# A change to a kernel

A Trainium2 kernel in raw Bass. Each change is traced through the code before it is run; then its result is given, and at the end why.

## The inputs

From the reference program:

~~~python
D_MODEL = 1024
BATCH = 1
SEQ = 512
DEPTH = 2
GRID_W = 64
N_MEM = 256
HEAD_DIM = 64
N_BRANCH = 4
BRANCH_WIDTH = D_MODEL // N_BRANCH
IN_WIDTH = 9 * BRANCH_WIDTH
RET_HEADS = BRANCH_WIDTH // HEAD_DIM
RET_CHUNK = 128
ROPE_THETA = 10000.0
POOL_WINDOWS = (2, 4, 8, 16)
POOL_GROUPS = len(POOL_WINDOWS)
POOL_GROUP_DIM = BRANCH_WIDTH // POOL_GROUPS
NA_HEADS = BRANCH_WIDTH // HEAD_DIM
NA_WIN_ROWS = 8
NA_WIN_COLS = 16
NA_QBLOCK_COLS = 16
NA_KBLOCK_COLS = 2 * NA_QBLOCK_COLS
MEM_HEADS = BRANCH_WIDTH // HEAD_DIM
FF_HIDDEN = -(-8 * D_MODEL // (3 * 256)) * 256
NEG_INF = -1e30
EPS = 1e-6
MEM_LEN = 256
NORM_EPS = 1e-6
BLOCK = 128
SWA_HEADS = 8
SWA_KV_HEADS = 2
SWA_WINDOW = 128
MLA_HEADS = 8
MLA_Q_RANK = 384
MLA_KV_RANK = 256
MLA_NOPE_DIM = 64
MLA_ROPE_DIM = 32
MLA_V_DIM = 64
A_Q = SWA_HEADS * HEAD_DIM
A_KV = SWA_KV_HEADS * HEAD_DIM
EVEN_IN = A_Q + 2 * A_KV + MLA_Q_RANK + MLA_KV_RANK + MLA_ROPE_DIM
DIL_HEADS = D_MODEL // HEAD_DIM
X_HEADS = 4
def setup_inputs(seed=0):
    out = dict(first_inputs(seed))
    for name, value in second_inputs(seed + 1).items():
        if name != "x":
            out[name + "_2"] = value
    return out
def setup_inputs(seed=0):
    import zlib
    import numpy as np
    out = dict(_drawn_inputs(seed))
    spreads = {}
    factors = {'norm_mem_g': 8.0,
     'ret_norm_g': 6.57,
     'pool_scale': 4.115,
     'na_q_norm_g': 8.0,
     'na_k_norm_g': 8.0,
     'na_rpb': 8.0,
     'mem_q_norm_g': 8.0,
     'mem_k_norm_g': 8.0,
     'norm_ffn_g': 2.91,
     'l0_mix_norm_2': 8.0,
     'l0_sinks_2': 64.0,
     'l0_q_norm_2': 8.0,
     'l0_kv_norm_2': 8.0,
     'l0_x_norm_2': 8.0,
     'l0_mem_norm_2': 8.0,
     'l0_ffn_norm_2': 8.0,
     'l1_mix_norm_2': 8.0,
     'l1_x_norm_2': 8.0,
     'l1_mem_norm_2': 8.0,
     'l1_ffn_norm_2': 25.116,
     'final_norm_2': 7.848}
    for name, (base, spread) in spreads.items():
        noise = np.random.default_rng([zlib.crc32(name.encode()), seed]).standard_normal(out[name].shape)
        drawn = base * np.exp(spread * noise) if base else spread * noise
        out[name] = __import__('jax').numpy.asarray(drawn.astype(out[name].dtype))
    for name, factor in factors.items():
        out[name] = (out[name] * factor).astype(out[name].dtype)
    return out
~~~

## The kernel

This version passes the check below. Parts that the changes do not touch are left out, as marked.

~~~python
from contextlib import ExitStack, contextmanager
import numpy as np
import concourse.bass as bass
from concourse import mybir
F32 = mybir.dt.float32
F32R = mybir.dt.float32r
I32 = mybir.dt.int32
ACT = mybir.ActivationFunctionType
ALU = mybir.AluOpType
AX_X = mybir.AxisListType.X
P = 128
D = 1024
S = 512
MEM = 256
HD = 64
KT = D // P
# ... lines 17 to 29 left out
RW, RA, RD = 4, 4, 2
RR = 2
COLS = {}
def _columns():
    at = 0
# ... lines 35 to 45 left out
NCOL = _columns()
# ... lines 47 to 54 left out
FRONT = [0, 1, 7, 4, 2, 3, 5, 8, 6, 9, 10, 12, 13, 15, 16, 17, 11, 19, 14, 18, 20, 21, 24, 25, 26, 27]
# ... lines 56 to 58 left out
LAYER = chunk_counts()[0]
# ... lines 60 to 64 left out
class Counts:
# ... lines 66 to 70 left out
    def take(self, name):
        i = self.n.get(name, 0)
        self.n[name] = i + 1
        return i
    def at(self, name, i):
        return i + 1 + CREDIT.get(name, 0) + self.loop.get(SAME.get(name, name), 0)
# ... lines 77 to 83 left out
    def repeat(self, eng, times, per):
        first = dict(self.n)
# ... lines 86 to 102 left out
        self.ins, self.order = ins, order
    def then_inc(self, sem, by):
        self.ins.then_inc(sem, by)
        self.order.last, self.order.item = sem, None
        self.order.count(sem)
# ... lines 108 to 110 left out
class InOrder:
# ... lines 112 to 120 left out
    def wait(self):
        if self.last and self.item is not None:
            self.eng.wait_ge(self.last, self.counts.bank(self.item)[1])
        elif self.last:
            c, name = self.counts, self.last.name
            self.eng.wait_ge(self.last, c.given[name] + CREDIT.get(name, 0) + c.loop.get(SAME.get(name, name), 0))
    def activation(self, *args, **kw):
        self.wait()
        return Signalled(self.scalar.activation(*args, **kw), self)
    def tensor_tensor(self, *args):
        self.wait()
        return Signalled(self.vector.tensor_tensor(*args), self)
    def tensor_scalar(self, *args):
        self.wait()
        return Signalled(self.vector.tensor_scalar(*args), self)
    def scalar_tensor_tensor(self, *args):
        self.wait()
        return Signalled(self.vector.scalar_tensor_tensor(*args), self)
    def tensor_copy(self, *args):
        self.wait()
        return Signalled(self.vector.tensor_copy(*args), self)
    def tensor_reduce(self, *args, **kw):
        self.wait()
        return Signalled(self.vector.tensor_reduce(*args, **kw), self)
    def tensor_tensor_reduce(self, *args):
        self.wait()
        return Signalled(self.vector.tensor_tensor_reduce(*args), self)
    def reciprocal(self, *args):
        self.wait()
        return Signalled(self.vector.reciprocal(*args), self)
    def memset(self, *args):
        self.wait()
        return Signalled(self.vector.memset(*args), self)
class Phase:
# ... lines 155 to 198 left out
    def prepare(self, p):
        return [(self, p, what) for what in self.pieces()]
# ... lines 201 to 212 left out
def front(mem, na):
# ... lines 214 to 233 left out
    return one_run((mem, na), beside)
# ... lines 235 to 291 left out
def schedule(ph, after=()):
    n = len(ph.tiles)
    total = ph.pairs * n
    for s in range(0, total + 4, 2):
        p, a = divmod(s, n)
        if s < total:
            if a == 0:
                todo = ph.prepare(p + 1) if p + 1 < ph.pairs else list(after)
# ... lines 300 to 303 left out
            if todo:
                for _ in range(share[a // 2]):
# ... lines 306 to 310 left out
def build(nc, dram):
    ctx = ExitStack()
    with ctx:
        def sb(name, shape, dt=F32):
            return ctx.enter_context(nc.sbuf_tensor(name, shape, dt))
        def sem(name):
            return ctx.enter_context(nc.semaphore(name))
        x = sb("x_res", [P, KT, S])
        h_hi, h_lo = sb("h_hi", [P, KT, S], F32R), sb("h_lo", [P, KT, S], F32R)
# ... lines 320 to 322 left out
        raw = sb("w_raw", [P, RR, 1024])
# ... lines 324 to 340 left out
        rope = sb("rope", [P, 4, S])
        mats = sb("mats", [P, 5, P])
        ident, blockones, ones, swap64, swap96 = (mats[:, k] for k in range(5))
        par = sb("par", [P, NCOL])
# ... lines 345 to 348 left out
        rm_a, rm_x = vbuf[:, 2048 - MEM:2048], rope[:, 2, 0:MEM]
# ... lines 350 to 356 left out
        mne_hi, mne_lo = (h[:, 0:4].rearrange("p a n -> p (a n)").rearrange("p (k n) -> p k n", n=MEM)
                          for h in (h_hi, h_lo))
# ... lines 359 to 363 left out
        head_mean = (tabs[:, :], rope[:, 2])
# ... lines 365 to 377 left out
        pd = [ctx.enter_context(nc.psum_tensor(f"pd{i}", [P, S], F32)) for i in range(RD)]
        po = [ctx.enter_context(nc.psum_tensor(f"po{i}", [P, S], F32)) for i in range(2)]
        loaded = [sem(f"chunk_loaded{j}") for j in range(RR)]
        rounded = sem("chunk_rounded")
# ... lines 382 to 388 stand in the diff
        pa_full = sem("pa_full")
        pa_done = [sem(f"pa_done{b}") for b in range(RA)]
        pd_full, pd_done = sem("pd_full"), sem("pd_done")
        sq_full, sq_used = sem("sq_full"), sem("sq_used")
# ... lines 393 to 398 left out
        t_full, hi_full, split_full = sem("t_full"), sem("hi_full"), sem("split_full")
# ... lines 400 to 414 left out
        acc_part = sem("acc_part")
# ... lines 416 to 423 left out
            eng.wait_ge(pa_done[b], count)
        def col(name, k=0):
            return par[:, COLS[name] + k:COLS[name] + k + 1]
# ... lines 427 to 435 stand in the diff
                sp.dma_start(raw[:, at % RR], dram["w"][row]).then_inc(loaded[at % RR], 16)
            def load_halves(at, row, half):
                sp.wait_ge(wsplit, at - RR + 1)
                part = dram["w"][row:row + 2, :, 512 * half:512 * half + 512].rearrange("a p n -> p a n")
                sp.dma_start(raw[:, at % RR].rearrange("p (a n) -> p a n", a=2), part).then_inc(loaded[at % RR], 16)
            def straight(first, last, ahead):
                if first % RR:
                    load(first, first + ahead)
                    first += 1
                if last % RR:
                    straight(first, last - 1, ahead)
                    return load(last - 1, last - 1 + ahead)
                with sp.Fori(first // RR, last // RR) as i:
                    for j in range(RR):
# ... lines 450 to 463 stand in the diff
                if isinstance(row, int):
                    load(begin + k, 2 * LAYER + row)
                else:
                    load_halves(begin + k, 2 * LAYER + row[0], row[1])
            straight(begin + len(SECOND), NLOADED, 2 * missing + 3)
        @block.gpsimd
        def _(pool):
            def split(i, j, first):
                pool.wait_ge(loaded[j % RR], (i * (RW // RR) + j // RR + 1) * 16)
                if not first:
                    pool.wait_ge(cdone, (i - 1) * RW + j + 1)
                pool.sem_inc(turn, 1)
                for at in (0, 512):
                    half = slice(at, at + 512)
                    ins = nc.gpsimd.tensor_scalar(w_hi[:, j, half], raw[:, j % RR, half], 1.0, 1.0, ALU.mult, ALU.mult)
                ins.then_inc(rounded, 1)
                pool.wait_ge(rounded, i * RW + j + 1)
                for at in range(0, 1024, 256):
# ... lines 482 to 487 stand in the diff
            with pool.Fori(1, NLOADED // RW) as i:
                for j in range(RW):
                    split(i, j, False)
            for j in range(NLOADED % RW):
                split(NLOADED // RW, j, False)
        @block.tensor
        def _(pe):
            n = Counts()
# ... lines 496 to 503 stand in the diff
                return pa[i % RA]
            def bank_d():
                i = n.take("pd_done")
                pe.wait_ge(pd_done, n.free("pd_done", i, RD))
                return pd[i % RD]
            def products(out, weights, acts, first=True, last=True, hold=None, waits=None):
                k_n = len(weights)
                for k in range(k_n):
# ... lines 512 to 516 left out
                    for e, (a, b) in enumerate(((wh, ah), (wh, al), (wl, ah))):
                        ins = mm(out, a, b, start=(first and k == 0 and e == 0),
# ... lines 519 to 523 left out
            H = (h_hi, h_lo)
            B = (b_hi, b_lo)
            MN = (mn_hi, mn_lo)
            EARLY = (mne_hi, mne_lo)
            def act_tile(src, k, cols=slice(None)):
                return src[0][:, k, cols], src[1][:, k, cols]
# ... lines 530 to 541 stand in the diff
            def square_sum(k_n, mat, width=S):
                bank = bank_a()
                for k in range(k_n):
                    i = n.take("sq_used")
                    pe.wait_ge(sq_full, n.at("sq_full", i))
                    mm(bank[:, 0:width], mat, sq[:, i % 2, 0:width], start=(k == 0), stop=(k == k_n - 1))\
# ... lines 548 to 553 left out
            def stream_norm(final=False):
                n.take("acc_used")
                bank = bank_a()
                split, summed = n.last("split_full"), n.last("acc_part")
                last = n.n["acc_part"] - 1
                squared = n.at("sx_full", last)
                def sum_up():
                    pe.wait_ge(acc_part, summed - 1)
                    mm(bank[:, :], ones, acc, start=True, stop=False)
                    pe.wait_ge(sx_full, squared)
                    mm(bank[:, :], ones, pair2[:, last % 2], start=False, stop=True).then_inc(acc_used, 1)
                if final:
                    sum_up()
                else:
                    n.late_split, n.sum_up = split, sum_up
            def rot(mat):
# ... lines 570 to 573 left out
                mm(bank[:, :], mat, qs[:, i], start=True, stop=True).then_inc(pd_full, 1)
# ... lines 575 to 584 left out
            def piece(ph, p, what):
                if what in ("Cq", "Ck"):
# ... lines 587 to 589 left out
                    elif ph.kind not in ("na", "mem"):
# ... lines 591 to 612 left out
                elif what == "Mn":
                    for _ in range(KT // 2):
# ... lines 615 to 618 left out
                elif what == "M":
                    bank = bank_a()
                    pe.wait_ge(latent_sq_full, 5 + KT)
                    for k in range(KT):
                        ins = mm(bank[:, 0:MEM], ones, mem_early[:, k], start=(k == 0), stop=(k == KT - 1))
# ... lines 624 to 646 left out
                elif what in ("Q", "V"):
# ... lines 648 to 650 left out
                    for k in range(k_n):
                        ins = mm(bank[:, :], ones, latent_sq[k], start=(k == 0), stop=(k == k_n - 1))
                    n.take("pa_full")
                    ins.then_inc(pa_full, 1)
                elif what in ("NQ", "NV"):
                    for _ in range(3 if what == "NQ" else 2):
# ... lines 657 to 680 left out
                elif what in ("Nq", "Nk"):
                    n.ready[ph.kind, p] = n.take("qk_full")
                    square_sum(1, blockones, MEM if (ph.kind, what) == ("mem", "Nk") else S)
                elif what == "Tv":
                    wait_read(pe, n, n.vt_item)
                    for first, last in ((0, 4), (4, 7)) if ph.kind == "na" else ((0, 4),):
                        bank = bank_a()
                        wide = HD if ph.kind == "na" else P
                        for g in range(first, last):
                            ins = nc.tensor.transpose(bank[:, (g - first) * P:(g - first) * P + P],
# ... lines 691 to 713 left out
            def run(steps):
                base, two = {}, []
                for what, ph, p, a in steps:
# ... lines 717 to 750 left out
                    elif what == "O":
# ... lines 752 to 766 left out
                        for dst, val, prob, k in order:
                            ins = mm(dst, val, prob, start=(k == 0), stop=(k == kn - 1))
# ... lines 769 to 774 left out
            def retention():
                item = {}
                for i in range(2 * ST + 1):
                    if i < 2 * ST:
# ... lines 779 to 781 left out
                        for j in range(2):
# ... lines 783 to 786 left out
                            mm(bank[:, :], kbuf[r, p, P * kt:P * kt + P], qbuf[r, p], start=True, stop=True)\
# ... lines 788 to 790 left out
                    if i >= 1:
# ... lines 792 to 795 left out
                        for j in range(2):
                            n.take("pv_done")
                            a = 512 * p + kt * P + HD * j
                            mm(po[p][HD * j:HD * j + HD, :], vbuf[:, a:a + HD], sm[:, 2 * ((i - 1) % 2) + j],
# ... lines 800 to 808 left out
            def pool_products():
                for m in range(2):
# ... lines 811 to 813 left out
                    for j in range(2):
                        r = slice(HD * j, HD * j + HD)
                        ins = mm(bank[r, :], poolw[r, m], qs[r, m], start=True, stop=True)
                    ins.then_inc(pool_out, 1)
                    n.take("split_full")
            def residual(src, k_n=KT, prepare=False, each=False):
                split = n.last("split_full")
                if not each:
                    pe.wait_ge(split_full, split - 1)
                per = {"cdone": 4, "pd_done": 4}
                if prepare:
                    per.update(split_full=4, acc_part=4)
                with n.repeat(pe, 2, per):
                    for m in range(4):
                        waits = (lambda k: pe.wait_ge(split_full, split - KT + 1 + k)) if each and m == 0 else None
                        linear(bank_d(), src, k_n, hold=lambda: pe.wait_ge(split_full, split), waits=waits)\
                            .then_inc(cdone, 1)
                        if prepare:
                            prepared()
            def ffn(last=False, memory_next=False):
                stream_norm()
                for number, g in enumerate(GROUPS):
# ... lines 836 to 853 left out
                    if ends and last:
                        for _ in range(KT):
# ... lines 856 to 880 left out
            def memory(ph):
# ... lines 882 to 885 left out
                split = n.last("split_full")
                item = {}
                n.cross_items.clear()
                for what, m in steps:
# ... lines 890 to 892 left out
                    if (what, m) == ("V", 0):
                        pe.wait_ge(split_full, split)
# ... lines 895 to 902 left out
                            ins = nc.tensor.transpose(bank[:, P * i:P * i + P], work[:, 4 + m % 2, P * i:P * i + P],
                                                      ident)
                        ins.then_inc(pa_full, 1)
                    else:
# ... lines 907 to 912 stand in the diff
                for k in range(KT):
                    ins = mm(bank[:, 0:MEM], ones, mem_sq[:, k], start=(k == 0), stop=(k == KT - 1))
                n.take("pa_full")
                ins.then_inc(pa_full, 1)
            for k in range(KT):
                prepared()
            for l in range(2):
                stream_norm()
                for m in range(KT):
                    n.take("split_full")
# ... lines 923 to 928 stand in the diff
                run(front(mem, na))
                retention()
                gates()
                residual((m_hi, m_lo), prepare=True, each=True)
# ... lines 933 to 945 left out
            def half_residual():
                split = n.last("split_full")
                pe.wait_ge(split_full, split - 1)
                for c in range(4):
                    s = next_chunk()
                    for m in range(2):
                        ins = linear(bank_d(), B, 4, 4, slot=s, w_0=4 * m,
                                     hold=lambda: pe.wait_ge(split_full, split))
# ... lines 954 to 969 left out
            residual(B, prepare=True)
# ... lines 971 to 973 left out
        def _(act):
# ... lines 975 to 980 left out
            def full_a(by_chunk, sums=False):
# ... lines 982 to 984 left out
                elif sums:
                    for _ in range(sums):
# ... lines 987 to 1008 left out
            def hi(dst, src, scale=1.0):
                n.take("split_full")
                f(dst, src, ACT.Copy, scale=scale).then_inc(hi_full, 1)
            def hi_t(dst, width=S):
                g = n.take("t_full")
                act.wait_ge(t_full, n.at("t_full", g))
                hi(dst, t[:, g % 2, 0:width])
# ... lines 1016 to 1041 left out
            def prepare(m, name=None):
                i = n.take("acc_part")
                act.wait_ge(x_full, n.last("x_full"))
                if name:
                    hi(h_hi[:, m], x[:, m], col(name, m))
                act.wait_ge(acc_part, n.free("acc_part", i, 2))
                f(pair2[:, i % 2], x[:, m], ACT.Square).then_inc(sx_full, 1)
            def log_and_exp():
                nc.scalar.preload_act_table_set("natural_log_exp_and_others")
# ... lines 1051 to 1074 left out
            def piece(ph, p, what):
                if what in ("Cq", "Ck"):
# ... lines 1077 to 1079 left out
                    elif ph.kind in ("na", "mem"):
# ... lines 1081 to 1177 left out
            def run(steps):
                banks = 0
                for what, ph, p, a in steps:
# ... lines 1181 to 1191 left out
                    if what == "S":
# ... lines 1193 to 1196 left out
                        bare = ph.kind in ("mem", "cross")
                        src = pd[banks % RD][:, 0:kn * P] if bare else pr[:, g % 5, 0:kn * P]
# ... lines 1199 to 1201 left out
                        if ph.kind == "swa":
                            head = p + 4 * j
                            f(es[:, g % 4:g % 4 + 1], col("b0_sink", head), ACT.Exp, bias=nm[:, g % 4:g % 4 + 1])\
# ... lines 1205 to 1211 left out
                    elif what == "O":
                        o = n.take("pv_done")
                        if a == tiles - 1:
                            act.wait_ge(pv_done, n.at("pv_done", o))
                            if ph.kind == "na":
                                hi(by_column_group(b_hi[:, ph.out + p]),
                                   po[p % 2][:, :].rearrange("p (g r c) -> p g r c", r=ROWS, c=GC))
                            else:
                                hi(b_hi[:, ph.out + p], po[p % 2][:, :])
# ... lines 1221 to 1246 left out
            def silu_of_gates():
# ... lines 1248 to 1251 left out
                log_and_exp()
            def pool_parts(l):
                for m in range(2):
                    act.wait_ge(pool_out, 2 * l + m + 1)
                    hi(b_hi[:, 2 + m], pd[m][:, :], col(f"a{l}_pool", m))
            def residual(sums=False, name=None):
# ... lines 1258 to 1261 left out
                for m in range(KT):
                    n.take("cdone")
                    n.take("x_full")
                    prepare(m, name)
            def ffn(next_name=None, between=None):
                stream_norm()
                for number, g in enumerate(GROUPS):
# ... lines 1269 to 1283 left out
                    if ends:
                        log_and_exp()
                    residual(ends, next_name)
            def gates(l):
# ... lines 1288 to 1299 left out
                for m in range(KT):
# ... lines 1301 to 1307 left out
                    hi(m_hi[:, m], po[m % 2][:, :])
                n.z.clear()
                log_and_exp()
            def memory_norm(name):
                act.wait_ge(aux_in[6], 16 * n.n["mem_in"])
                for k in range(KT):
                    hi(mn_hi[:, k], mraw[:, k], col(name, k))
            def memory(ph, name):
                if ph.layer:
                    memory_norm(name)
# ... lines 1318 to 1325 left out
                    else:
                        not_here()
            def load(dst, src, s):
                act.dma_start(dst, src).then_inc(s, 16)
# ... lines 1330 to 1348 stand in the diff
                for k, one in enumerate(before_front(mem, na)):
                    if l == 0 and k == 2:
                        exact_root(rm_a, full_a(False), MEM, kept=mem_temps[0])
                    piece(*one)
                run(front(mem, na))
                load(count, dram["count"], aux_in[3])
                load(poolw, dram["poolw"][l], aux_in[1])
# ... lines 1356 to 1358 left out
                if l == 1:
                    load(rope[:, 3].bitcast(I32), dram["pos"].partition_broadcast(P), aux_in[4])
                residual(True, f"a{l}_ffn")
                if l == 0:
                    load_mem("mem")
                def sines(number):
                    if number < 2:
                        for k in (2 * number, 2 * number + 1):
                            act.wait_ge(ang_full, k + 1)
                            f(rope[:, k], mrg[:, k], ACT.Sin).then_inc(trig_full, 1)
# ... lines 1369 to 1374 left out
            load_mem("mem2", mem_early)
            load(band, dram["tabs"][:, 1024:1280], aux_in[7])
            load(tabs[:], dram["tabs"][:, 512:1024], aux_in[5])
# ... lines 1378 to 1387 left out
            def half_residual(name):
                n.n["cdone"] += 4
                for m in range(8):
                    n.take("x_full")
                    prepare(m, name)
            half_residual("b0_x")
            def cross_and_ffn(l):
                cross = Phase("cross", 4, 4, layer=l)
                memory(cross, f"b{l}_mem")
# ... lines 1397 to 1399 left out
            load(tabs[:], dram["tabs"][:, 0:512], aux_in[5])
# ... lines 1401 to 1403 left out
            load_mem("mem2")
# ... lines 1405 to 1407 left out
            for k in range(KT):
                act.wait_ge(t_full, n.at("t_full", n.take("t_full")))
                act.dma_start(dram["out"][k], mrg[:, k]).then_inc(out_in, 16)
            act.wait_ge(out_in, 16 * KT)
        @block.vector
        def _(dve):
# ... lines 1414 to 1429 left out
            def lo(dst, src, hi_tile):
                g = n.take("split_full")
                dve.wait_ge(hi_full, n.at("hi_full", g))
                v.tensor_tensor(dst, src, hi_tile.bitcast(F32), ALU.subtract).then_inc(split_full, 1)
# ... lines 1434 to 1452 left out
            def memory_norm(name):
                dve.wait_ge(aux_in[6], 16 * (n.take("mem_in") + 1))
                for k in range(KT):
                    g = n.take("split_full")
                    dve.wait_ge(hi_full, n.at("hi_full", g))
                    v.scalar_tensor_tensor(mn_lo[:, k], mraw[:, k], col(name, k), mn_hi[:, k].bitcast(F32), ALU.mult,
                                           ALU.subtract).then_inc(split_full, 1)
# ... lines 1460 to 1464 left out
            def stream_norm():
                i = n.take("pa_done")
                n.take("acc_used")
                wait_root()
                v.scalar_tensor_tensor(pair2[:, 0], pa[i % RA][:, :], -0.5 / D, pair2[:, 1], ALU.mult, ALU.mult)\
                    .release(pa_done, i)
# ... lines 1471 to 1482 stand in the diff
                dve.wait_ge(sx_full, n.at("sx_full", i))
                if m == KT - 2 and n.n.get("acc_used"):
                    dve.wait_ge(acc_used, n.last("acc_used"))
                v.tensor_tensor(acc if m == KT - 2 else po[0][:, :], po[0][:, :], pair2[:, i % 2], ALU.add)\
                    .then_inc(acc_part, 1)
# ... lines 1488 to 1505 left out
            def roped(out, rows, tables, width=S, with_root=True, parts=pair2):
# ... lines 1507 to 1509 left out
                v.tensor_tensor(parts[:, 0], qs[:, q], rope[:, tables], ALU.mult).then_inc(dc, 1)
                c = n.at("dc", n.take("dc"))
                i = full_d(False)
                v.tensor_tensor(parts[:, 1], pd[i % RD][:, :], rope[:, tables + 1], ALU.mult).then_inc(pd_done, 1)
# ... lines 1514 to 1521 left out
            def note_a(k=1, is_qs=False):
                for _ in range(k):
# ... lines 1524 to 1527 left out
            def head_normed(out, gain, width=S):
# ... lines 1529 to 1533 left out
                v.scalar_tensor_tensor(out, rope[:, 3, 0:width], 1.5, out, ALU.subtract, ALU.mult).then_inc(qk_full, 1)
            def better_root(i, g, width=S):
                v.scalar_tensor_tensor(rope[:, 3, 0:width], pa[i % RA][:, 0:width], HD * EPS, head_mean[g % 2][:, 0:width],
                                       ALU.add, ALU.mult).release(pa_done, i)
            def piece(ph, p, what):
                if what in ("Cq", "Ck"):
                    if ph.kind in ("na", "mem"):
# ... lines 1541 to 1557 left out
                elif what == "G":
                    l = n.take("rates")
                    dec = par[:, COLS[f"a{l}_decf"]:COLS[f"a{l}_decf"] + 8]
# ... lines 1561 to 1564 left out
                    chain(v.tensor_tensor(lg[:, 3, :], lg[:, 1, :], lg[:, 2, :], ALU.subtract))
# ... lines 1566 to 1568 left out
                elif what == "Cp":
                    for _ in range(2):
# ... lines 1571 to 1588 left out
                elif what == "Nk":
                    wide = MEM if ph.kind == "mem" else S
                    head_normed(kbuf[:, ph.k_slot(p, 0), 0:wide], ph.params["k"], wide)
                elif what == "Mn":
                    if p == 0:
                        dve.wait_ge(aux_in[6], 16 * (n.take("mem_in") + 1))
                    for k in range(4 * p, 4 * p + 4):
                        g = n.take("split_full")
                        dve.wait_ge(hi_full, n.at("hi_full", g))
                        v.scalar_tensor_tensor(mne_lo[:, k], mem_early[:, k], col("b0_mem", k),
                                               mne_hi[:, k].bitcast(F32), ALU.mult, ALU.subtract).then_inc(split_full, 1)
# ... lines 1600 to 1629 left out
                elif what in ("NQ", "NV"):
                    wait_root()
                    if what == "NQ":
                        tiles, r, up, out = range(3), latent_root[0], 4, (h_lo, h_hi)
# ... lines 1634 to 1726 left out
            def retention(l):
                first = n.n["pv_done"]
                dve.wait_ge(pv_done, n.at("pv_done", first - 1))
                for i in range(2 * ST + 1):
                    if i < 2 * ST:
# ... lines 1732 to 1735 left out
                        if i >= 2:
                            dve.wait_ge(pv_done, n.at("pv_done", first + 2 * (i - 2) + 1))
# ... lines 1738 to 1749 left out
            def beside_ret(l, what, p):
# ... lines 1751 to 1759 left out
                elif what == "E":
# ... lines 1761 to 1763 left out
                    chain(scaled(r, po[p][:, :], col(f"a{l}_ret", p), r))
                    better_root(n.squares[p], g)
                    chain(v.scalar_tensor_tensor(r, rope[:, 3], 1.5, r, ALU.subtract, ALU.mult))
# ... lines 1767 to 1771 left out
            def pool_steps(l):
# ... lines 1773 to 1778 left out
                for m in range(2):
# ... lines 1780 to 1796 left out
                    for rows, src in done:
                        yield v.tensor_tensor(qs[rows, m], src[rows, 16:16 + S], flat(m, 0, S, rows), ALU.subtract)
# ... lines 1799 to 1802 left out
            def pool_parts(l):
                for m in range(2):
# ... lines 1805 to 1807 left out
                    dve.wait_ge(hi_full, n.at("hi_full", g))
                    v.scalar_tensor_tensor(b_lo[:, 2 + m], pd[d % RD][:, :], col(f"a{l}_pool", m),
                                           b_hi[:, 2 + m].bitcast(F32), ALU.mult, ALU.subtract).then_inc(pd_done, 1)
# ... lines 1811 to 1814 left out
            def add_x(m, by_chunk=True):
# ... lines 1816 to 1819 left out
                v.tensor_tensor(xtile(m), xtile(m), pd[d % RD][:, :], ALU.add).then_inc(pd_done, 1)
# ... lines 1821 to 1823 left out
            def residual(name=None, split=True):
                if name:
                    clear_sum()
                    for m in range(KT):
                        add_x(m)
                        prepare(m, name, split)
# ... lines 1830 to 1834 left out
            def ffn(next_name, between=None, beside=None):
                stream_norm()
                for number, g in enumerate(GROUPS):
                    def up(j):
# ... lines 1839 to 1845 left out
                        v.tensor_tensor(t[:, tt % 2], pd[d % RD][:, :], sg[:, i % 4], ALU.mult).then_inc(pd_done, 1)
# ... lines 1847 to 1854 left out
                    if beside and number < 2:
                        steps = beside(number)
                        for j in range(g):
                            up(j)
                            for _ in range(3):
# ... lines 1860 to 1872 left out
            def gates(l):
# ... lines 1874 to 1879 left out
                for m in range(KT):
# ... lines 1881 to 1884 left out
                    for b in range(4):
                        d = full_d(b == 3)
                        v.tensor_tensor(gate[b] if b else merged, pd[d % RD][:, :], gate[b], ALU.mult)\
# ... lines 1888 to 1896 left out
            def memory(ph, name):
                if ph.layer:
                    memory_norm(name)
                stream_norm()
                for what, m in memory_steps(ph.pairs) if ph.layer else early_memory_steps():
# ... lines 1902 to 1904 left out
                        note_a()
                    elif what == "V":
                        of_memory(work[:, 4 + m % 2, 0:MEM], rm_x)
                    else:
# ... lines 1909 to 1915 stand in the diff
            dve.sem_inc(sq_used, 2)
            dve.sem_inc(qk_full, 2)
            dve.sem_inc(pv_done, 2)
            dve.sem_inc(acc_part, 2)
# ... lines 1920 to 1923 left out
            for l in range(2):
                chain(v.tensor_scalar(sgain[:, 2 * l:2 * l + 1], col(f"a{l}_naq"), 0.125, None, ALU.mult))
                chain(v.tensor_scalar(sgain[:, 2 * l + 1:2 * l + 2], col(f"a{l}_mq"), 0.125, None, ALU.mult))
            n.n["x_full"] = 8
            def angles(which):
# ... lines 1929 to 1933 left out
                if which == 0:
                    dve.wait_ge(aux_in[4], 16)
                    yield chain(v.tensor_copy(mrg[:, 4], rope[:, 3].bitcast(I32)))
                yield chain(v.tensor_scalar(mrg[:, 5], mrg[:, 4], col("inv64" if which == 0 else "inv96"), None, ALU.mult))
                for is_sin in range(2):
# ... lines 1939 to 1941 left out
                    yield chain(v.tensor_scalar(mrg[:, 6], mrg[:, 6], magic, None, ALU.subtract))
# ... lines 1943 to 1945 left out
                    yield chain(v.tensor_scalar(mrg[:, 7], mrg[:, 7], 0.0 if is_sin else float(np.pi / 2), 3.1415925,
                                                ALU.add, ALU.min))
                    yield v.tensor_scalar(mrg[:, 2 * which + is_sin], mrg[:, 7], -3.1415925, None, ALU.max)\
                        .then_inc(ang_full, 1)
# ... lines 1950 to 1960 stand in the diff
                for k, one in enumerate(before_front(mem, na)):
                    if l == 0 and k == 2:
                        note_a()
                        exact_root(rm_a, MEM, kept=mem_temps[0], step=mem_temps[1], end=rm_full)
                    piece(*one)
                run(front(mem, na))
# ... lines 1967 to 1979 left out
            chain(v.tensor_scalar(nsink[:, :], par[:, COLS["b0_sink"]:COLS["b0_sink"] + 8], -1.0, None, ALU.mult))
# ... lines 1981 to 1993 left out
            def half_residual(name):
                clear_sum()
                for m in range(8):
                    add_x(m, m % 2 == 1)
                    prepare(m, name)
            half_residual("b0_x")
            def cross_and_ffn(l):
                cross = Phase("cross", 4, 4, layer=l)
                memory(cross, f"b{l}_mem")
# ... lines 2003 to 2007 left out
            for k in range(2):
                chain(v.tensor_tensor(rope[:, k], rope[:, k], rx[:, :], ALU.mult))
# ... lines 2010 to 2014 left out
            for k in range(KT):
                n.take("t_full")
                scaled(mrg[:, k], x[:, k], col("final", k), rx[:, :]).then_inc(t_full, 1)
# ... lines 2018 to 2026 left out
    out, at = [], 0
# ... lines 2028 to 2036 left out
def _stream(a):
    zero = np.zeros((P, 1024), np.float32)
    out = []
    for l in range(2):
        rq, rk, rv, rg, pv, nq, nk, nv, mq = (_chunks(w) for w in np.split(a["w_in"][l], 9, axis=1))
        mk, mv = (_chunks(w) for w in np.split(a["w_mem_kv"][l], 2, axis=1))
# ... lines 2043 to 2053 left out
    def cross(l):
        k, v = np.split(a[f"l{l}_w_xkv_2"], 2, axis=1)
# ... lines 2056 to 2082 left out
    wq, wk, wv = np.split(a["l1_w_qkv_2"], 3, axis=1)
# ... lines 2084 to 2089 left out
def _params(a):
    par = np.zeros((P, NCOL), np.float32)
    def put(name, g):
        g = g.reshape(-1, P).T
        par[:, COLS[name]:COLS[name] + g.shape[1]] = g
    for l in range(2):
        for name, key in (("mix", "norm_mix_g"), ("mem", "norm_mem_g"), ("ffn", "norm_ffn_g"), ("ret", "ret_norm_g"),
                          ("pool", "pool_scale")):
            put(f"a{l}_{name}", a[key][l])
        for name, key in (("naq", "na_q_norm_g"), ("nak", "na_k_norm_g"), ("mq", "mem_q_norm_g"),
                          ("mk", "mem_k_norm_g")):
            put(f"a{l}_{name}", np.concatenate([a[key][l]] * 2))
        for name, key in (("decf", "ret_decay_fwd"), ("decb", "ret_decay_bwd")):
            c = COLS[f"a{l}_{name}"]
            par[:, c:c + 4] = a[key][l][None]
        for name, key in (("mix", "mix_norm"), ("x", "x_norm"), ("mem", "mem_norm"), ("ffn", "ffn_norm")):
            put(f"b{l}_{name}", a[f"l{l}_{key}_2"])
    put("b0_qn", a["l0_q_norm_2"])
    put("b0_kvn", a["l0_kv_norm_2"])
    par[:, COLS["b0_sink"]:COLS["b0_sink"] + 8] = a["l0_sinks_2"][None]
    put("final", a["final_norm_2"])
    row = np.arange(P)
    inv = (np.float32(THETA) ** (-np.arange(32, dtype=np.float32) / np.float32(32))).astype(np.float32)
    par[:, COLS["inv64"]] = inv[row % 32] * np.where(row % HD < 32, -1, 1)
# ... lines 2114 to 2116 left out
def _tables():
# ... lines 2118 to 2128 left out
    mats = np.zeros((P, 5, P), np.float32)
# ... lines 2130 to 2137 left out
    rope = np.stack([np.cos(ang), np.sin(ang) * np.where(r % HD < 32, -1, 1)[:, None]], axis=1).astype(np.float32)
# ... lines 2139 to 2144 left out
def _na_bias(rpb):
# ... lines 2146 to 2149 left out
    for b in range(4):
# ... lines 2151 to 2154 left out
        row = kr[None] - qr[:, None] + 7
# ... lines 2156 to 2158 left out
def kernel(**inputs):
# ... lines 2160 to 2162 left out
    tabs, delta, mats, rope1, cnt = _tables()
# ... lines 2164 to 2173 left out
    dram = {k: nc.dram_tensor(f"in_{k}", v.shape, mybir.dt.from_np(v.dtype), kind="ExternalInput").ap()
            for k, v in arrays.items()}
    dram["out"] = nc.dram_tensor("out_y", (KT, P, S), F32, kind="ExternalOutput").ap()
# ... lines 2177 to 2180 left out
~~~

## The check

Each version is built for the chip and then run in the instruction-level simulator with its race detector on. The run must end, and the outputs must be finite and agree with the reference within bounds. A version can fail by a data race, a semaphore race, a deadlock, NaN or inf, wrong values, a read of memory that it has not written, or a refusal by the build. The simulator fills memory that was never written with NaN and refuses most reads of bytes that still belong to an earlier tile. The race detector takes semaphore waits and drains, with what follows from them, as order. Queue order serves between TensorE's matmuls and transposes, except in the row-tile case below; on another engine it does not order a compute instruction's write after an earlier compute instruction's read, whatever the distance. It also counts as data races, when nothing orders them, two engines on one PSUM bank and 32-partition quadrant, reads included; two matmuls from different row tiles of one tiling mode into one bank and quadrant; and two Pool instructions in which different Q7 cores both read or both write the same 16 partitions, the cores being counted from each operand's start partition. A wait on an engine's compute instruction covers its earlier compute instructions. Most reads of SBUF or PSUM bytes last written under another tensor's name are refused, padding included.

## Change 1, to the kernel above

~~~diff
--- before.py
+++ after.py
@@ -382,7 +382,8 @@
         turn = sem("pool_turn")
         wsplit = sem("wsplit")
         cdone = sem("cdone")
-        const_in = sem("const_in")
+        const_in, mats_in = sem("const_in"), sem("mats_in")
+        first_part = sem("first_chunk_part")
         x_in = [sem(f"x_in{k}") for k in range(KT)]
         rope_in = sem("rope_in")
         aux_in = [sem(f"aux_in{j}") for j in range(8)]
@@ -427,9 +428,6 @@
         @block.sync
         def _(sp):
             sp.dma_start(par[:], dram["par"]).then_inc(const_in, 16)
-            sp.dma_start(mats[:], dram["mats"]).then_inc(const_in, 16)
-            for k in range(KT):
-                sp.dma_start(x[:, k], dram["x"][:, k]).then_inc(x_in[k], 16)
             def load(at, row):
                 if at >= RR:
                     sp.wait_ge(wsplit, at - RR + 1)
@@ -450,14 +448,20 @@
                         sp.wait_ge(wsplit, (i - 1) * RR + j + 1)
                         sp.dma_start(raw[:, j], dram["w"][bass.ds(i * RR + j + ahead, 1)].rearrange("a p n -> (a p) n"))\
                           .then_inc(loaded[j], 16)
+            load(0, FRONT[0])
+            for k in range(KT):
+                if k == KT // 2:
+                    load(1, FRONT[1])
+                sp.dma_start(x[:, k], dram["x"][:, k]).then_inc(x_in[k], 16)
+            sp.dma_start(mats[:], dram["mats"]).then_inc(mats_in, 16)
+            sp.dma_start(rope[:, 0:2], dram["rope1"]).then_inc(rope_in, 16)
             n_front = len(FRONT)
             missing = 24 + 5 * KT - n_front
             for l in range(2):
                 begin = l * (LAYER - missing)
                 for k, row in enumerate(FRONT):
-                    load(begin + k, l * LAYER + row)
-                    if l == 0 and k == 1:
-                        sp.dma_start(rope[:, 0:2], dram["rope1"]).then_inc(rope_in, 16)
+                    if l or k >= RR:
+                        load(begin + k, l * LAYER + row)
                 straight(begin + n_front, (l + 1) * (LAYER - missing), (l + 1) * missing)
             begin = 2 * (LAYER - missing)
             for k, row in enumerate(SECOND):
@@ -482,6 +486,8 @@
                     part = slice(at, at + 256)
                     ins = nc.gpsimd.tensor_tensor(w_lo[:, j, part], raw[:, j % RR, part], w_hi[:, j, part].bitcast(F32),
                                                   ALU.subtract)
+                    if first and j == 0 and at < 768:
+                        ins.then_inc(first_part, 1)
                 ins.then_inc(wsplit, 1)
             for j in range(RW):
                 split(0, j, True)
@@ -496,8 +502,12 @@
             mm = nc.tensor.matmul
             def next_chunk():
                 c = n.take("cdone")
-                pe.wait_ge(wsplit, n.at("wsplit", c))
+                if c:
+                    pe.wait_ge(wsplit, n.at("wsplit", c))
                 return c % RW
+            def wait_first_chunk(k):
+                if k % 2 == 0:
+                    pe.wait_ge(*((first_part, k // 2 + 1) if k < 6 else (wsplit, 1)))
             def bank_a():
                 i = n.take("pa_done")
                 wait_read(pe, n, i - RA)
@@ -530,12 +540,15 @@
             def linear(bank, src=H, k_n=KT, k_0=0, width=S, slot=None, w_0=0, hold=None, waits=None):
                 s = next_chunk() if slot is None else slot
                 split, n.late_split = n.late_split, None
+                starts = n.n["cdone"] == 1
                 if split:
                     def waits(k):
+                        if starts:
+                            wait_first_chunk(k)
                         pe.wait_ge(split_full, split - (k_n - 1 - k))
                 ins = products(bank[:, 0:width], [w_tile(s, w_0 + k) for k in range(k_n)],
                                [act_tile(src, k_0 + k) for k in range(k_n)], hold=hold, waits=waits)
-                if split:
+                if split and not starts:
                     n.sum_up()
                 return ins
             n.late_split = None
@@ -907,6 +920,8 @@
                         linear(bank_a(), MN, width=MEM).then_inc(cdone, 1)
                         n.cross_items = n.cross_items[-7:] + [n.n["pa_done"] - 1]
             pe.wait_ge(set_up, 1)
+            for _ in range(12):
+                mm(pd[0][:, 0:P], par[:, 0:P], par[:, 0:P], start=True, stop=True)
             def first_memory_root():
                 bank = bank_a()
                 pe.wait_ge(mem_sq_full, KT)
@@ -923,6 +938,8 @@
                 mem, na = Phase("mem", 2, 6), Phase("na", 2, 4)
                 for k, one in enumerate(before_front(mem, na)):
                     if l == 0 and k == 2:
+                        pe.wait_ge(mats_in, 16)
+                        n.sum_up()
                         first_memory_root()
                     piece(*one)
                 assert n.n.get("pd_done", 0) % RD == 0
@@ -1330,19 +1347,25 @@
             def load_mem(name, to=mraw):
                 n.take("mem_in")
                 load(to, dram[name], aux_in[6])
+            log_and_exp()
             act.wait_ge(set_up, 1)
             n.n["x_full"] = 8
-            load_mem("mem")
-            log_and_exp()
             for k in range(KT):
                 act.wait_ge(x_in[k], 16)
-                prepare(k, "a0_mix")
+                hi(h_hi[:, k], x[:, k], col("a0_mix", k))
+                if k == KT // 2:
+                    load_mem("mem")
+            for k in range(KT):
+                prepare(k)
             act.wait_ge(aux_in[6], 16)
             for k in range(KT):
                 f(mem_sq[:, k], mraw[:, k], ACT.Square).then_inc(mem_sq_full, 1)
             for l in range(2):
-                memory_norm(f"a{l}_mem")
+                if l:
+                    memory_norm(f"a{l}_mem")
                 stream_norm()
+                if l == 0:
+                    memory_norm(f"a{l}_mem")
                 act.wait_ge(split_full, n.last("split_full"))
                 load(nabias[:], dram["nabias"][l], aux_in[0])
                 mem, na = Phase("mem", 2, 6), Phase("na", 2, 4)
@@ -1471,12 +1494,14 @@
                 chain(v.scalar_tensor_tensor(rx[:, :], pair2[:, 0], 1.5, rx[:, :], ALU.add, ALU.mult))
             def clear_sum():
                 chain(v.memset(po[0][:, :], D * EPS / P))
-            def prepare(m, name, split=True):
+            def remainder(m, name):
+                g = n.take("split_full")
+                dve.wait_ge(hi_full, n.at("hi_full", g))
+                v.scalar_tensor_tensor(h_lo[:, m], x[:, m], col(name, m), h_hi[:, m].bitcast(F32), ALU.mult,
+                                       ALU.subtract).then_inc(split_full, 1)
+            def prepare(m, name=None, split=True):
                 if split:
-                    g = n.take("split_full")
-                    dve.wait_ge(hi_full, n.at("hi_full", g))
-                    v.scalar_tensor_tensor(h_lo[:, m], x[:, m], col(name, m), h_hi[:, m].bitcast(F32), ALU.mult,
-                                           ALU.subtract).then_inc(split_full, 1)
+                    remainder(m, name)
                 i = n.take("acc_part")
                 if m == KT - 1:
                     return v.give(acc_part)
@@ -1909,7 +1934,7 @@
                         of_memory(kbuf[:, m, 0:MEM], rm_x)
             chain(v.memset(epst[:, 0:1], EPS))
             chain(v.memset(epst[:, 1:2], 1.0))
-            dve.wait_ge(const_in, 16 * 2)
+            dve.wait_ge(const_in, 16)
             for b in range(RA):
                 dve.sem_inc(pa_done[b], 1)
             dve.sem_inc(pd_done, RD)
@@ -1950,11 +1975,16 @@
             clear_sum()
             for k in range(KT):
                 dve.wait_ge(x_in[k], 16)
-                prepare(k, "a0_mix")
-            dve.wait_ge(rope_in, 16)
+                remainder(k, "a0_mix")
+            for k in range(KT):
+                prepare(k, split=False)
             for l in range(2):
-                memory_norm(f"a{l}_mem")
+                if l:
+                    memory_norm(f"a{l}_mem")
                 stream_norm()
+                if l == 0:
+                    memory_norm(f"a{l}_mem")
+                    dve.wait_ge(rope_in, 16)
                 mem = Phase("mem", 2, 6, {"q": sgain[:, 2 * l + 1:2 * l + 2], "k": col(f"a{l}_mk")})
                 na = Phase("na", 2, 4, {"q": sgain[:, 2 * l:2 * l + 1], "k": col(f"a{l}_nak")}, l)
                 n.pool, n.pool_item = pool_steps(l), []
~~~

### Trace

1. The diff, hunk by hunk:
   - Semaphores `mats_in` and `first_part` are added, and `const_in` now counts `par` only.
   - SP: order becomes par, chunk 0, x[0..3], chunk 1, x[4..7], `mats`, `rope[:, 0:2]`. The FRONT loop skips k < RR at l = 0.
   - Pool: the first chunk's w_lo quarters 0..2 increment `first_part`.
   - PE: `next_chunk` skips the wait for c = 0, and `wait_first_chunk` is added. `linear` delays `sum_up` for the first chunk. Twelve matmuls go into `pd[0]`. `mats_in` wait and `sum_up` come at k = 2.
   - ACT: table preload moves before `set_up`, the eight `hi` come before the eight squares, `load_mem("mem")` sits after k = 4, and `memory_norm` follows `stream_norm` at l = 0.
   - DVE: `remainder` is split out of `prepare`, `const_in` waits for 16, and `memory_norm` and `rope_in` follow `stream_norm`.

2. SP loads. Is a chunk loaded twice or dropped? `load(0, FRONT[0])` and `load(1, FRONT[1])` go to slots 0 and 1, each raising `loaded[...]` to 16. The loop at l = 0 resumes at k = 2 with `wsplit` 2 - 2 + 1 = 1, then k = 3 with 2. The last, k = 61, waits for 60. At l = 1 all 62 are loaded. The stream is unchanged.

3. Pool counts. For `split(0, 0, True)`, `at` = 0, 256 and 512 give `first_part` 1, 2, 3, and 768 gives `wsplit` 1. No instruction gets two increments. PE's trips: k = 0 waits for 1 (columns 0..255), k = 2 for 2, k = 4 for 3, k = 6 for `wsplit` 1. Odd k uses the second tile of the same quarter. Is w_hi also covered? Pool executes `pool.wait_ge(rounded, 1)` after both w_hi halves and before any w_lo quarter, so each count covers w_hi whole. Both semaphores have one incrementing engine.

4. Could chunk 0 be read with no wait? `next_chunk` skips only for c = 0, and `starts` is true when `cdone` has just become 1. `split` is set by the preceding `stream_norm`, so `waits` is redefined and calls `wait_first_chunk(k)`. The lines in `products` that call it are left out. Its existing use waits for individual h_lo tiles through the same parameter. The second chunk has c = 1 and waits for `wsplit` 2.

5. Warm-up operands. Is `par[:, 0:P]` inside `par`? The printed names give for each a-layer 8+8+8+2+2+4+4+4 = 40 columns, hence 80, and each b-layer 32, hence 64. That is already 144, above 128. All of `par` arrives by one DMA, DVE waits for `const_in` 16, and PE waits for `set_up`. Output is 128 fp32 columns in one bank. `pd[0]`'s later writers are PE matmuls in queue order, and its readers wait on later PE increments. DVE's running sum is in `po[0]`, another bank.

6. Who reads `mats` without the old wait? `ones`, `blockones`, `swap64` and `ident` are PE operands. The delayed `sum_up` and `first_memory_root` both follow `pe.wait_ge(mats_in, 16)`. Pieces 0 and 1 precede it. A "Cq"/"Ck" projection uses only weights and h; an "Nq" there would use `blockones`. The list in `before_front` is left out.

7. Does the delayed sum create a cycle? ACT's `stream_norm` waits for the sum, DVE's waits for the root, and the memory splits 9..16 follow on both. So PE's pieces 0 and 1 must need neither them nor evacuated banks. `split` for H is 8, raised by the eight `remainder` calls before any of this. If a piece before k = 2 read MN, it would need 16 and hang. However, memory's root is formed by DVE only at k == 2, and memory's projection is scaled by that root, so such a projection naturally belongs at or after k = 2. FRONT's opening 0, 1, 7 also fits two H projections. The exact pieces remain unseen.

8. Bank credit in the same window. The sum takes pa item 0 and, if each piece takes one bank, the projections take 1 and 2 and the memory root takes item 3. With RA = 4 no release is needed before `sum_up`. In fact `sum_up` runs before `first_memory_root` asks for its bank, so one more item would also fit. If pd were used instead, RD = 2 holds two items. No cycle follows from the expected pieces.

9. ACT and DVE counts. `hi` number k gives `hi_full` k + 1 and `remainder(k)` waits for the same. `remainder` also waits for `x_in[k]`. Then ACT squares i = 0, 1 freely by the two credits of `acc_part`, and square i = 2 waits for DVE's sum 0. DVE's `prepare(k, split=False)` waits for `sx_full`. At i = 6 the sum goes to `acc`, and i = 7 is only given and left in `pair2[:, 1]` for PE. ACT's squares have no DVE dependency other than these sums, and DVE's remainders need only the earlier `hi` calls, so neither blocks the other.

10. Is `pair2` overwritten before the late `sum_up` reads it? DVE's stream update follows `wait_root()`, whose root comes from the sum's bank. The last sum matmul carries `acc_used`, so its completion covers the read of `pair2[:, 1]`. The closure's `summed`, `last` and `squared` were taken at `stream_norm`, so moving the call leaves its thresholds intact.

11. Memory input. `load_mem` starts after hi 4. ACT then waits for `aux_in[6]` 16 before `mem_sq`, and DVE's `memory_norm` waits for 16. Both engines moved it together, so splits 9..16 still match. The `nabias` load still waits for `split_full` 16. Writes to `mn_hi` come later than before relative to `mem_sq`, which had no PE wait between them previously; the layout lines are left out.

12. Rope and tables. DVE waits for `rope_in` before building the phases and processing pieces, while `stream_norm` uses `pair2`, `rx` and pa. The early preload takes no tensor on its printed line. DVE's in-order helper now meets `acc_part` as last signal before `stream_norm`, the same transition as after a prepared residual.

13. Weighing. Counts, first reads and partial chunk waits all close. The riskiest access is the late `sum_up` of `ones`, `acc` and `pair2`, closed by `mats_in` together with its own `acc_part` and `sx_full` waits. What stays open is whether the unseen pieces 0 and 1 are plain H projections; otherwise a deadlock would come first. The forecast is a pass.

Verdict before the run: it passes the check (chance of passing: 77 in 100).

### Result

The version failed with a semaphore race.

~~~text
SemaphoreRace: PE (I-694) waits for semaphore $161 acc_part >= 9, which can be met by DVE (I-19124) (incremented it to 3), DVE (I-19127) (incremented it to 4), DVE (I-19130) (incremented it to 5), DVE (I-19133) (incremented it to 6), DVE (I-19136) (incremented it to 7), DVE (I-19139) (incremented it to 8), DVE (I-19142) (incremented it to 9) and also by DVE (I-19124) (incremented it to 3), DVE (I-19127) (incremented it to 4), DVE (I-19130) (incremented it to 5), DVE (I-19133) (incremented it to 6), DVE (I-19136) (incremented it to 7), DVE (I-19139) (incremented it to 8), DVE (I-19143) (incremented it to 10): on hardware the wait may pass after either.
~~~

## Trying a fix

PE's wait is `pe.wait_ge(acc_part, summed - 1)` in `sum_up`: two credits plus seven DVE sums make 9, and the eighth item, `v.give(acc_part)`, makes 10. I-19124 to I-19142 are those sums, from 3 to 9; I-19143 is the gift. The message says that the gift can land before sum 6, so 9 can be reached while `acc` is unfinished. In the old loop the m = 7 remainder stood between them, and its `self.wait()` waited for sum 6 first. The new loop calls `prepare(k, split=False)`, so at m = 7 the gift follows sum 6 with no wait. A repair must order the gift after sum 6 without making it wait for PE. `v.wait()` before it does so for every caller; in `residual` and `half_residual`, `add_x` or a remainder already gives that order.

~~~diff
--- before.py
+++ after.py
@@ -1505,4 +1505,5 @@
                 i = n.take("acc_part")
                 if m == KT - 1:
+                    v.wait()
                     return v.give(acc_part)
                 dve.wait_ge(sx_full, n.at("sx_full", i))
~~~

At m = 7 the helper's last signal is sum 6, so `v.wait()` should wait for `acc_part` 9 before the gift makes 10. PE's count can then be met only with sum 6 done. Other callers wait for a remainder or an `add_x` that depends on no later gift, so no cycle or new count is expected. The left-out body of the helper and the unseen pieces before k = 2 remain the risk, as a hidden race or deadlock could show next. Chance of passing: 80 in 100.

The patched version passed the check.

The run confirms that ordering the gift after sum 6 removes the race and that no second fault follows; the patched version was not run on a chip. The patch cures the fault. Because it sits in the shared `prepare`, it adds more order than needed for other callers: with the remainder kept, the gift now also waits for remainder 7 to finish, and that overlap is given up. No other printed place needs mending. The try says that a repair must order the gift after sum 6 without making it wait for PE; that is stricter than the rule, since a gift ordered after PE's wait could not be counted by that wait and would be safe as well.

## Why change 1 failed

The deciding rule comes from the check and the message: a counted wait must not be met by different sets of increments. The gift is ordered neither after PE's wait nor after all the increments that it counts. Before the change, `self.wait()` inside the h_lo `v.scalar_tensor_tensor` gave the second order.

The body of `give` is left out; a bare queue increment is the likely reading. A chip is then exposed too: the Trainium skill's PSUM page says a sequencer-only increment can fire while earlier engine work is in flight. Whether PE's late arrival would hide this was not run.

The trace in hindsight. Step 9 went wrong. It says "At i = 6 the sum goes to `acc`, and i = 7 is only given", then tests only for blocking. It assumed that the last increment must follow the one before it. Listing the waits removed with the h_lo subtraction of m = 7 would have shown the gap: the printed calls of `self.wait()` stand inside compute methods, and the gift directly follows the m = 6 add.

Step 10 says moving the call "leaves its thresholds intact". The threshold is intact, but it no longer proves the add finished. Step 12's "same transition as after a prepared residual" does not hold for what precedes the gift: there `add_x(m)` issues a waiting `v.tensor_tensor` first, even without the split. Whether it holds for the last signal that the helper keeps before `stream_norm` rests on the left-out body of `give`. Step 13's "Counts, first reads and partial chunk waits all close" falls with step 9, and so does its claim that the late read of `acc` is closed by its own `acc_part` wait. The possible deadlock kept open in step 7 is absent: the patched version keeps those lines and ended.

To carry over. When a compute instruction is moved away from in front of a bare semaphore increment, check whether its implicit wait was what ordered that increment after the preceding operation's increment of the same semaphore, especially where a consumer waits for a count below the last.
